# A change to a kernel

A Trainium2 kernel in Tile for eight cores. Each change is traced through the code before it is run; then its result is given, and at the end why.

## The inputs

From the reference program:

~~~python
D_MODEL = 1024
BATCH = 1
SEQ = 256
DEPTH = 1
DEC_BATCH = 1
DEC_SEQ = 1024
PAST_LEN = 128
SSD_WIDTH = D_MODEL
SSD_HEADDIM = 64
SSD_HEADS = SSD_WIDTH // SSD_HEADDIM
SSD_GROUPS = 2
SSD_HPG = SSD_HEADS // SSD_GROUPS
SSD_STATE = 128
SSD_CHUNK = 128
CONV_K = 5
CONV_CH = SSD_WIDTH + 2 * SSD_GROUPS * SSD_STATE
GLA_HEADS = 4
GLA_KEY = D_MODEL // 2
GLA_VAL = D_MODEL
GLA_DK = GLA_KEY // GLA_HEADS
GLA_DV = GLA_VAL // GLA_HEADS
GLA_LOWRANK = 16
GLA_GATE_NORM = 16.0
GLA_CHUNK = 64
MIX_WIDTH = SSD_WIDTH + GLA_VAL
IN_SIZES = (SSD_WIDTH, SSD_WIDTH, SSD_GROUPS * SSD_STATE, SSD_GROUPS * SSD_STATE, SSD_HEADS, SSD_HEADS,
            GLA_KEY, GLA_KEY, GLA_VAL, GLA_VAL, GLA_LOWRANK)
IN_PROJ = sum(IN_SIZES)
MEM_TOKENS = 256
MEM_HEADS = 4
MEM_HD = D_MODEL // MEM_HEADS
D_FF = 4 * D_MODEL
ALPHA = (2 * DEPTH) ** 0.25
BETA = (8 * DEPTH) ** -0.25
LN_EPS = 1e-5
RMS_EPS = 1e-5
kernel_name = "hybrid_ssd_gla_memory_encoder"
_first_inputs = setup_float32
~~~

The reference program's inputs, by name, type and shape, before any split over the cores:

~~~text
x_prompt: bfloat16 [1, 256, 1024]
x_sample: bfloat16 [1, 1024, 1024]
mem_prompt: bfloat16 [1, 256, 1024]
mem_sample: bfloat16 [1, 256, 1024]
w_in: bfloat16 [1, 1024, 5680]
conv_w: bfloat16 [1, 5, 1536]
conv_b: bfloat16 [1, 1536]
a_log_f: bfloat16 [1, 16]
a_log_b: bfloat16 [1, 16]
dt_bias_f: bfloat16 [1, 16]
dt_bias_b: bfloat16 [1, 16]
d_skip: bfloat16 [1, 16]
ssd_norm_g: bfloat16 [1, 1024]
w_gk_f: bfloat16 [1, 16, 512]
b_gk_f: bfloat16 [1, 512]
w_gk_b: bfloat16 [1, 16, 512]
b_gk_b: bfloat16 [1, 512]
gla_norm_g: bfloat16 [1, 256]
w_out: bfloat16 [1, 2048, 1024]
ln1_g: bfloat16 [1, 1024]
ln1_b: bfloat16 [1, 1024]
w_mq: bfloat16 [1, 1024, 1024]
w_mk: bfloat16 [1, 1024, 1024]
w_mv: bfloat16 [1, 1024, 1024]
w_mo: bfloat16 [1, 1024, 1024]
ln2_g: bfloat16 [1, 1024]
ln2_b: bfloat16 [1, 1024]
w_ff1: bfloat16 [1, 1024, 4096]
w_ff2: bfloat16 [1, 4096, 1024]
ln3_g: bfloat16 [1, 1024]
ln3_b: bfloat16 [1, 1024]
~~~

## The kernel

This version passes the check below. Parts that the changes do not touch are left out, as marked.

~~~python
import numpy as np
import ml_dtypes
from concourse import mybir
import concourse.bass as bass
BF = mybir.dt.bfloat16
F32 = mybir.dt.float32
AF = mybir.ActivationFunctionType
OP = mybir.AluOpType
PSUM = bass.MemoryType.PSUM
RG = [list(range(8))]
ALPHA = 2.0 ** 0.25
T = 1280
NCH = 10
NPART = 2
def input_shard_spec():
    return {}
def _consts():
    j = np.arange(128)[:, None].astype(np.float64)
    s = np.arange(128)[None, :].astype(np.float64)
    one = np.ones((128, 1))
    jc = j
    le = (j <= s) * 1.0
# ... lines 23 to 38 left out
def kernel(tc, ins, outs):
    nc = tc.nc
    P = {k: (v[0] if len(v.shape) > 0 else v) for k, v in ins.items()}
# ... lines 42 to 45 left out
    vpid = nc.vector.partition_id()
    gpid = nc.gpsimd.partition_id()
    apid = nc.scalar.partition_id()
    tpid = nc.tensor.partition_id()
    sS, pS, grpS = spid % 2, spid // 2, spid // 4
    sV, pV = vpid % 2, vpid // 2
    sG, pG = gpid % 2, gpid // 2
    sA = apid % 2
    def ds(start, n):
        return bass.ds(start, n)
    import contextlib
    es = contextlib.ExitStack()
    with es:
        keep = es.enter_context(tc.tile_pool(name="keep", bufs=1))
        wring = es.enter_context(tc.tile_pool(name="wring", bufs=4))
        cst = keep.tile([128, cpack.shape[1]], BF, name="cst")
        def C(n):
            o, w = coff[n]
            return cst[:, o:o + w]
        ident = C("ident")
        sendo = keep.tile([128, 4, 2, 2, 160], BF, name="sendo")
        sendy = keep.tile([128, 4, 2, 2, 160], BF, name="sendy")
        recvo = keep.tile([128, 8, 2, 160], BF, name="recvo")
        xres = keep.tile([128, 8, 160], BF, name="xres")
        eps = keep.tile([128, 1], F32, name="eps")
        nc.vector.memset(eps[:], 1e-5)
        prm = keep.tile([128, 56], F32, name="prm")
        R_LN = {1: (0, 8), 2: (16, 24), 3: (32, 40)}
        R_SSDG = 48
        np_, ns_ = 32 // NPART, 128 // NPART
        PT = np_ + ns_
        mixes = contextlib.ExitStack()
        with mixes:
            mx = mixes.enter_context(tc.tile_pool(name="mx", bufs=1))
            wk = mixes.enter_context(tc.tile_pool(name="wk", bufs=2))
            wcp = mixes.enter_context(tc.tile_pool(name="wcp", bufs=4))
            pmm = mixes.enter_context(tc.tile_pool(name="pmm", bufs=3, space=PSUM))
            ptp = mixes.enter_context(tc.tile_pool(name="ptp", bufs=2, space=PSUM))
            psm = mixes.enter_context(tc.tile_pool(name="psm", bufs=3, space=PSUM))
            wr = win.rearrange("(k p) n -> p k n", p=128)
            perm = keep.tile([128, 128], BF, name="perm")
            permd = nc.inline_tensor(np.concatenate([np.eye(128), np.eye(128)[::-1]], 0).astype(ml_dtypes.bfloat16), name="permd")
            NCK = 5
            xn = mx.tile([128, NCK, 1024], BF, name="xn", tag="xn")
            def load_x(c):
                if c == 0:
                    src = P["x_prompt"][ds(sS * 128, 128), :]
                else:
                    src = P["x_sample"][ds((c - 1) * 128 + sS * (7 - 2 * (c - 1)) * 128, 128), :]
                nc.sync.dma_start(out=xn[:, c, :], in_=src)
            nc.sync.dma_start(out=perm[:], in_=permd[ds(sS * 128, 128), :])
            load_x(0)
            w_t = mx.tile([128, 8, 304], BF, name="w_t", tag="wth")
            nc.sync.dma_start(out=w_t[:, :, 0:256], in_=wr[:, :, ds(3616 + pS * 256, 256)])
            nc.scalar.dma_start(out=w_t[:, :, 256:288], in_=wr[:, :, 2560:2592])
            nc.scalar.dma_start(out=w_t[:, :, 288:304], in_=wr[:, :, 5664:5680])
# ... lines 102 to 106 left out
            xh = mx.tile([4, 1024], BF, name="xh", tag="xh")
            for i in range(2):
                nc.sync.dma_start(out=xh[i:i + 1, :], in_=P["x_prompt"][ds(128 + i - sS * (1 + 2 * i), 1), :])
                nc.sync.dma_start(out=xh[2 + i:3 + i, :], in_=P["x_sample"][ds(512 + i - sS * (1 + 2 * i), 1), :])
            wc = {}
            def load_c(names, cols):
                t = wcp.tile([128, 8, 256], BF, name="wcs")
                o = 0
                for (st, n) in cols:
                    nc.sync.dma_start(out=t[:, :, o:o + n], in_=wr[:, :, ds(st, n)])
                    o += n
                for i, n in enumerate(names):
                    wc[n] = t[:, :, 128 * i:128 * i + 128]
            load_c(("k0", "q0"), ((3104 + pS * 128, 128), (2592 + pS * 128, 128)))
            wgk = mx.tile([17, 256], BF, name="wgk")
            dtb = mx.tile([128, 32], BF, name="dtb")
            alog = mx.tile([128, 32], BF, name="alog")
            fbw = mx.tile([17, 2, 128], BF, name="fbw")
            for d, (w, b) in enumerate((("w_gk_f", "b_gk_f"), ("w_gk_b", "b_gk_b"))):
                nc.gpsimd.dma_start(out=fbw[0:16, d, :], in_=P[w][:, ds(pG * 128, 128)])
                nc.gpsimd.dma_start(out=fbw[16:17, d, :], in_=P[b][ds(pG * 128, 128)].unsqueeze(0))
            for d, (b, a) in enumerate((("dt_bias_f", "a_log_f"), ("dt_bias_b", "a_log_b"))):
                nc.gpsimd.dma_start(out=dtb[:, 16 * d:16 * d + 16], in_=P[b].partition_broadcast(128))
                nc.gpsimd.dma_start(out=alog[:, 16 * d:16 * d + 16], in_=P[a].partition_broadcast(128))
            prow = mx.tile([26, 128], BF, name="prow")
            cwo = [pG * 256, pG * 256 + 128, 1024 + (gpid // 4) * 128, 1280 + (gpid // 4) * 128]
            for i in range(4):
                nc.gpsimd.dma_start(out=prow[5 * i:5 * i + 5, :], in_=P["conv_w"][:, ds(cwo[i], 128)])
            nc.gpsimd.dma_start(out=prow[20:22, :], in_=P["conv_b"][ds(cwo[0], 256)].rearrange("(a b) -> a b", b=128))
            for i in range(2, 4):
                nc.gpsimd.dma_start(out=prow[20 + i:21 + i, :], in_=P["conv_b"][ds(cwo[i], 128)].unsqueeze(0))
            nc.gpsimd.dma_start(out=prow[24:26, :], in_=P["gla_norm_g"].rearrange("(a b) -> a b", b=128))
            dsk = mx.tile([128, 16], BF, name="dsk")
            nc.gpsimd.dma_start(out=dsk[:], in_=P["d_skip"].partition_broadcast(128))
            prow2 = mx.tile([56, 128], BF, name="prow2")
            for i, n in enumerate(["ln1_g", "ln1_b", "ln2_g", "ln2_b", "ln3_g", "ln3_b", "ssd_norm_g"]):
                nc.gpsimd.dma_start(out=prow2[8 * i:8 * i + 8, :], in_=P[n].rearrange("(a b) -> a b", b=128))
            load_c(("x0", "x1"), ((1024 + pS * 256, 256),))
            load_c(("B0", "C0"), ((2048 + grpS * 128, 128), (2304 + grpS * 128, 128)))
# ... lines 146 to 148 left out
            def load_w(key, src, eng):
                t = wring.tile([128, 8, 1024], BF, name="wt")
                for q4 in range(4):
                    eng.dma_start(out=t[:, 2 * q4:2 * q4 + 2, :], in_=src[:, 2 * q4:2 * q4 + 2, :])
                ring[key] = t
            wo = P["w_out"].rearrange("(k p) n -> p k n", p=128)
            xrt = wring.tile([128, 8, 1024], BF, name="wt")
            xrecvG = xrt[:, 0:4, :].rearrange("p a (b f) -> p (a b) f", b=2)
            xrecvS = xrt[:, 4:8, :].rearrange("p a (b f) -> p (a b) f", b=2)
            load_w("wo0", wo[:, 0:8, :], nc.sync)
            load_w("wo1", wo[:, 8:16, :], nc.sync)
            load_w("mq", P["w_mq"].rearrange("(k p) n -> p k n", p=128), nc.sync)
            mn = []
            for m in range(2):
                t = wcp.tile([128, 2, 1024], BF, name="wcs")
                nc.sync.dma_start(out=t[:], in_=P["mem_prompt" if m == 0 else "mem_sample"].rearrange("(a p) n -> p a n", p=128))
                mn += [t[:, 0, :], t[:, 1, :]]
            XW = 648
            xT = keep.tile([128, 8, XW], BF, name="xT", tag="xT")
            nc.gpsimd.memset(sendo[:], 0.0)
            nc.gpsimd.memset(sendy[:], 0.0)
            nc.vector.memset(xT[:, :, 0:2], 0.0)
            nc.vector.memset(xT[:, :, 132:134], 0.0)
            v = mx.tile([128, NCK, 256], BF, name="v")
            dtr = mx.tile([128, NCK, 32], F32, name="dtr")
            lrT = mx.tile([32, NCK * 128], BF, name="lrT")
            nc.vector.memset(lrT[:], 1.0)
            sp = mx.tile([128, NCK, 256], BF, name="sp", tag="sp")
            def cs(c):
                return slice(c * 128, (c + 1) * 128)
            def xs_(c):
                o = 2 if c == 0 else 134 + (c - 1) * 128
                return slice(o, o + 128)
            def front_tp(c):
                tp = ptp.tile([128, 8, 128], BF, name="tp")
                for k in range(8):
                    nc.tensor.transpose(tp[:, k, :], xn[:, c, k * 128:(k + 1) * 128], perm[:])
                nc.vector.tensor_copy(xT[:, 0:5, xs_(c)], tp[:, 0:5, :])
                nc.scalar.copy(xT[:, 5:8, xs_(c)], tp[:, 5:8, :])
            def front_mm(c):
                pt = pmm.tile([128, 304], F32, name="mm")
                for k in range(8):
                    nc.tensor.matmul(pt[:], xT[:, k, xs_(c)], w_t[:, k, :], start=(k == 0), stop=(k == 7))
                lrt = wk.tile([128, 16], BF, name="lrt")
                nc.vector.tensor_copy(lrt[:], pt[:, 288:304])
                nc.vector.tensor_copy(dtr[:, c, :], pt[:, 256:288])
                nc.scalar.copy(v[:, c, :], pt[:, 0:256])
                return lrt
            def front_lr(c, lrt):
                tp2 = ptp.tile([128, 8, 128], BF, name="tp")
                nc.tensor.transpose(tp2[0:16, 0, :], lrt[:], ident)
                return nc.vector.tensor_copy(lrT[0:16, cs(c)], tp2[0:16, 0, :])
            with tc.manual_schedule(engines={mybir.EngineType.PE, mybir.EngineType.DVE, mybir.EngineType.Activation}):
                front_tp(0)
                front_tp(1)
                prev = None
                for c in range(NCK):
                    lrt = front_mm(c)
                    if c + 2 < NCK:
                        front_tp(c + 2)
                    if prev is not None:
                        front_lr(*prev)
                    prev = (c, lrt)
                lastf = front_lr(*prev)
            tp = ptp.tile([128, 8, 128], BF, name="tp")
# ... lines 214 to 217 left out
            XR = [(2, 0, 128), (134, 128, 512)]
            def proj(name, evac):
                for (x0, t0, n) in XR:
                    pm = pmm.tile([128, 512], F32, name="mm")
                    for k in range(8):
                        nc.tensor.matmul(pm[:, 0:n], wc[name][:, k, :], xT[:, k, x0:x0 + n], start=(k == 0), stop=(k == 7))
                    evac(pm[:, 0:n], t0, n)
            qT = mx.tile([128, 640], BF, name="qT", tag="qT")
            kT = mx.tile([128, 640], BF, name="kT", tag="kT")
            proj("k0", lambda ps, t0, n: nc.vector.tensor_copy(kT[:, t0:t0 + n], ps))
            proj("q0", lambda ps, t0, n: nc.vector.tensor_scalar(out=qT[:, t0:t0 + n], in0=ps, scalar1=128.0 ** -0.5, scalar2=None, op0=OP.mult))
            tp = ptp.tile([128, 8, 128], BF, name="tp")
            nc.tensor.transpose(tp[:, 0, 0:26], prow[:], ident[0:26, 0:26])
            cwb = mx.tile([128, 26], F32, name="cwb")
            nc.vector.tensor_copy(cwb[:], tp[:, 0, 0:26])
            cwf = mx.tile([128, 4, 5], F32, name="cwf")
            for k in range(5):
                nc.vector.tensor_copy(cwf[:, :, k:k + 1], cwb[:, 0:20].rearrange("p (i k) -> p i k", k=5)[:, :, ds(k + sV * (4 - 2 * k), 1)])
            dg = mx.tile([128, 20, 128], BF, name="dg", tag="dg")
# ... lines 237 to 240 left out
            dskf = mx.tile([128, 2], F32, name="dskf")
            for h2 in range(2):
                nc.vector.tensor_copy(dskf[64 * h2:64 * h2 + 64, :], dsk[64 * h2:64 * h2 + 64, :].rearrange("p (q t h) -> p q t h", t=2, h=2)[:, ds(pV, 1), :, h2:h2 + 1].rearrange("p q t h -> p (q t h)"))
            diagD = mx.tile([128, 2, 128], BF, name="diagD")
# ... lines 245 to 249 left out
            for c in range(NCK):
                pg = psm.tile([128, 256], F32, name="sm")
                nc.tensor.matmul(pg[:], lrT[0:17, cs(c)], wgk[:], start=True, stop=True)
                nc.scalar.activation(sp[:, c, :], pg[:], AF.Softplus, scale=-1.0)
            dts = mx.tile([128, NCK, 32], F32, name="dts")
            nc.vector.tensor_tensor(out=dtr[:], in0=dtr[:], in1=dtb[:].unsqueeze(1).broadcast_to((128, NCK, 32)), op=OP.add)
            lsp = nc.scalar.activation(dts[:], dtr[:], AF.Softplus)
            aneg = mx.tile([128, 32], F32, name="aneg")
            with tc.issue_after(lsp.ins):
                nc.scalar.activation(aneg[:], alog[:], AF.Exp)
            dt8 = mx.tile([128, NCK, 8], F32, name="dt8")
            an8 = mx.tile([128, 8], F32, name="an8")
# ... lines 262 to 265 left out
            a8 = mx.tile([128, NCK, 8], F32, name="a8")
            nc.vector.scalar_tensor_tensor(out=a8[:], in0=dt8[:], scalar=-1.0, in1=an8[:].unsqueeze(1).broadcast_to((128, NCK, 8)), op0=OP.mult, op1=OP.mult)
            a8b = mx.tile([128, 8, NCK], BF, name="a8b")
# ... lines 269 to 274 left out
            pd = psm.tile([128, 2, 8, NCK], F32, name="sm")
            nc.tensor.matmul(pd[:, 0, 0:4, :].rearrange("p d c -> p (d c)"), C("gt"), aA, start=True, stop=True)
            nc.tensor.matmul(pd[:, 0, 4:8, :].rearrange("p d c -> p (d c)"), C("lt"), aB, start=True, stop=True)
            nc.tensor.matmul(pd[:, 1].rearrange("p d c -> p (d c)"), C("ones"), a8b[:].rearrange("p d c -> p (d c)"), start=True, stop=True)
            dec = mx.tile([128, 2, 8, NCK], F32, name="dec")
            nc.scalar.activation(dec[:], pd[:], AF.Exp)
            Eall = mx.tile([128, NCK, 4, 128], BF, name="Eall")
            Call = mx.tile([128, 8, 4, 128], BF, name="Call")
            for c in range(NCK):
                am = wk.tile([128, 8, 128], BF, name="am")
                for i8 in range(8):
                    eng = nc.gpsimd if i8 % 3 == 2 else nc.vector
                    eng.tensor_scalar(out=am[:, i8, :], in0=C("gt") if i8 < 4 else C("lt"), scalar1=a8[:, c, i8:i8 + 1], scalar2=1.0, op0=OP.mult, op1=OP.mult)
                pe = psm.tile([128, 4, 128], F32, name="sm")
                for h in range(4):
                    nc.tensor.matmul(pe[:, h, :], am[:, h, :], C("le"), start=True, stop=False)
                    nc.tensor.matmul(pe[:, h, :], am[:, 4 + h, :], C("ge"), start=False, stop=True)
                nc.scalar.activation(Eall[:, c], pe[:], AF.Exp)
                for d in range(2):
                    if d == 0 and c <= 1:
                        continue
                    pa = psm.tile([128, 4, 128], F32, name="sm")
                    for h in range(4):
                        nc.tensor.matmul(pa[:, h, :], a8b[:, 4 * d + h, c:c + 1].broadcast_to((128, 128)), C("le") if d == 0 else C("ge"), start=True, stop=True)
                    nc.scalar.activation(Call[:, c if d else 3 + c], pa[:], AF.Exp)
            qt = mx.tile([128, NCK, 2, 128], BF, name="qt")
            kt = mx.tile([128, NCK, 2, 128], BF, name="kt")
            gsc = mx.tile([128, NCK, 4], F32, name="gsc")
            ktok = mx.tile([128, NCK, 2, 128], BF, name="ktok")
            for c in range(NCK):
                pS_ = psm.tile([128, 2, 130], F32, name="sm")
                nc.tensor.matmul(pS_[:, 0, :], sp[:, c, 0:128], C("lec"), start=True, stop=True)
                nc.tensor.matmul(pS_[:, 1, :], sp[:, c, 128:256], C("gec"), start=True, stop=True)
                eq = wk.tile([128, 2, 128], BF, name="eq")
                ek = wk.tile([128, 2, 128], BF, name="ek")
# ... lines 310 to 314 left out
                tp = ptp.tile([128, 8, 128], BF, name="tp")
# ... lines 316 to 318 left out
            hp = mx.tile([128, 8, 256], BF, name="hp")
            gsx = mx.tile([128, NCK, 2], F32, name="gsx")
            nc.vector.tensor_tensor(out=gsx[:, 0:4, 0], in0=gsc[:, 0:4, 1], in1=gsc[:, 1:5, 0], op=OP.mult)
            nc.vector.tensor_tensor(out=gsx[:, 1:5, 1], in0=gsc[:, 1:5, 3], in1=gsc[:, 0:4, 2], op=OP.mult)
            xsG = mx.tile([128, 512], BF, name="xsG")
            xsS = mx.tile([128, 512], BF, name="xsS")
            xrG = mx.tile([128, 512], BF, name="xrG", tag="xh")
            xrS = mx.tile([128, 512], BF, name="xrS")
            def exchange(dst, src):
                with tc.collective(replica_groups=RG, shared_outs=[dst], sems=1) as cc:
                    (rs,) = cc.sems
                    inc = cc.remote_dma_broadcast_einops(dst, src[:], remote_sem=rs, repeat="R P F -> S P R F")
                    cc.wait_inc(rs, inc, acquire=[dst])
            for (c0, c1, q) in ((0, 1, 0), (1, 5, 1)):
                u = None
                for c in range(c0, c1):
                    pu = psm.tile([128, 256], F32, name="sm")
                    nc.tensor.matmul(pu[:], ktok[:, c, 0, :], v[:, c, :], start=True, stop=True)
                    un = wk.tile([128, 256], F32, name="uA", tag="u")
                    if u is None:
                        nc.vector.tensor_copy(un[:], pu[:])
                    else:
                        nc.vector.scalar_tensor_tensor(out=un[:], in0=u[:], scalar=gsx[:, c - 1, 0:1], in1=pu[:], op0=OP.mult, op1=OP.add)
                    u = un
                    if c == c1 - 1:
                        nc.scalar.activation(xsG[:, q * 256:(q + 1) * 256], u[:], AF.Copy, scale=gsc[:, c, 1:2])
                    else:
                        nc.scalar.activation(hp[:, 4 + c, :], u[:], AF.Copy, scale=gsx[:, c, 0:1])
            exchange(xrecvG, xsG)
            CT = {}
            for i, n in enumerate(("x0", "x1", "B0", "C0")):
                cb = mx.tile([128, XW], BF, name="cb%d" % (i % 2), tag="cb%d" % (i % 2))
                for hh in range(2):
                    pm = pmm.tile([128, 512], F32, name="mm")
# ... lines 353 to 355 left out
                CT[n] = mx.tile([128, 640], BF, name="ct_" + n)
                for (o, t0, nn) in ((0, 0, 128), (132, 128, 512)):
                    pm = pmm.tile([128, 512], F32, name="mm")
# ... lines 359 to 361 left out
            wx = mx.tile([128, NCK, 16], F32, name="wx")
            nc.vector.tensor_copy(wx[:, :, 0:8], dt8[:])
            nc.vector.tensor_tensor(out=wx[:, :, 8:16], in0=dt8[:], in1=dec[:, 0].rearrange("p d c -> p c d"), op=OP.mult)
            xw = mx.tile([128, NCK, 16, 64], BF, name="xw", tag="xn")
            Bt = mx.tile([128, NCK, 128], BF, name="Bt")
            hin = mx.tile([128, NCK, 2, 256], BF, name="hin", tag="wth")
            for c in range(NCK):
                tp = ptp.tile([128, 8, 128], BF, name="tp")
# ... lines 370 to 372 left out
                xt_ = wk.tile([128, 2, 128], BF, name="xt_")
                nc.scalar.copy(xt_[:], tp[:, 0:2, :])
                for kd, eng, xsrc in ((1, nc.vector, tp[:, 0:2, :]), (0, nc.gpsimd, xt_[:])):
                    eng.tensor_tensor(out=xw[:, c, 8 * kd:8 * kd + 8, :].rearrange("p (k h) d -> p k h d", h=4),
                                      in0=xsrc.rearrange("p t (h d) -> p (t h) d", h=2).unsqueeze(1).broadcast_to((128, 2, 4, 64)),
                                      in1=wx[:, c, 8 * kd:8 * kd + 8].rearrange("p (k h) -> p k h", h=4).unsqueeze(3).broadcast_to((128, 2, 4, 64)), op=OP.mult)
                nc.scalar.copy(Bt[:, c, :], tp[:, 2, :])
            def bdec(c, d):
                return dec[:, 1, 4 * d:4 * d + 4, c:c + 1].broadcast_to((128, 4, 64))
            def st_mm(c, d):
                pu = psm.tile([128, 256], F32, name="sm")
                nc.tensor.matmul(pu[:], Bt[:, c, :], xw[:, c, 8 + 4 * d:12 + 4 * d, :].rearrange("p h d -> p (h d)"), start=True, stop=True)
                return pu
            def r4(ap):
                return ap.rearrange("p (h d) -> p h d", h=4)
            for (c0, c1, q) in ((0, 1, 0), (1, 5, 1)):
                u = None
                for c in range(c0, c1):
                    pu = st_mm(c, 0)
                    last = c == c1 - 1
                    un = wk.tile([128, 256], F32, name="wA", tag="w")
                    if u is None:
                        nc.vector.tensor_copy(un[:], pu[:])
                    else:
                        nc.vector.tensor_tensor(out=r4(un[:]), in0=r4(u[:]), in1=bdec(c, 0), op=OP.mult)
                        nc.vector.tensor_tensor(out=un[:], in0=un[:], in1=pu[:], op=OP.add)
                    u = un
                    nc.scalar.copy(xsS[:, q * 256:(q + 1) * 256] if last else hin[:, c + 1, 0, :], u[:])
            exchange(xrecvS, xsS)
            tp = ptp.tile([128, 8, 128], BF, name="tp")
            nc.tensor.transpose(tp[:, 0, 0:56], prow2[:], ident[0:56, 0:56])
            nc.vector.tensor_copy(prm[:], tp[:, 0, 0:56])
            loc = mx.tile([128, 3, 256], BF, name="loc")
            u = None
            for c in (4, 3, 2):
                pu = st_mm(c, 1)
                un = wk.tile([128, 256], F32, name="wB", tag="w")
                if u is None:
                    nc.vector.tensor_copy(un[:], pu[:])
                else:
                    nc.vector.tensor_tensor(out=r4(un[:]), in0=r4(u[:]), in1=bdec(c, 1), op=OP.mult)
                    nc.vector.tensor_tensor(out=un[:], in0=un[:], in1=pu[:], op=OP.add)
                u = un
                nc.scalar.copy(loc[:, c - 2, :], u[:])
            dB = mx.tile([128, NCK, 4], F32, name="dB")
# ... lines 418 to 421 left out
            zs = mx.tile([128, 2, 640], BF, name="zs", tag="sp")
            gs = mx.tile([128, 2, 640], BF, name="gs")
            for t in range(2):
                proj("g%d" % t, lambda ps, t0, n: silus.append(nc.scalar.activation(gs[:, t, t0:t0 + n], ps, AF.Silu)))
                nc.gpsimd.tensor_scalar(out=gs[:, t, :], in0=gs[:, t, :], scalar1=cwb[:, 24 + t:25 + t], scalar2=1.0, op0=OP.mult, op1=OP.mult)
            for t in range(2):
                proj("z%d" % t, lambda ps, t0, n: silus.append(nc.scalar.activation(zs[:, t, t0:t0 + n], ps, AF.Silu)))
            with tc.issue_after(silus[-1].ins), tc.high_priority():
                nc.scalar.preload_act_table_set("natural_log_exp_and_others")
            G = mx.tile([128, NCK, 4, 128], BF, name="G")
            for c in range(NCK):
                pc = psm.tile([128, 128], F32, name="sm")
                nc.tensor.matmul(pc[:], CT["B0"][:, cs(c)], CT["C0"][:, cs(c)], start=True, stop=True)
                pfb = wk.tile([128, 2, 128], BF, name="pfb")
                nc.vector.tensor_tensor(out=pfb[:, 0, :], in0=pc[:], in1=C("le"), op=OP.mult)
                nc.vector.tensor_tensor(out=pfb[:, 1, :], in0=pc[:], in1=C("ge"), op=OP.mult)
                for d in range(2):
                    nc.vector.tensor_tensor(out=G[:, c] if d == 0 else Eall[:, c], in0=Eall[:, c], in1=pfb[:, d, :].unsqueeze(1).broadcast_to((128, 4, 128)), op=OP.mult)
                    if d == 0 and c <= 1:
                        continue
                    nc.gpsimd.tensor_tensor(out=Call[:, c if d else 3 + c], in0=Call[:, c if d else 3 + c], in1=CT["C0"][:, cs(c)].unsqueeze(1).broadcast_to((128, 4, 128)), op=OP.mult)
            x2z = mx.tile([128, NCK, 128], BF, name="x2z", tag="kT")
            nc.gpsimd.memset(x2z[:], 0.0)
            x1m = mx.tile([128, NCK, 128], BF, name="x1m", tag="qT")
            for c in range(NCK):
                x1 = psm.tile([128, 128], F32, name="sm")
                x2 = psm.tile([128, 64], F32, name="sm")
                q0, k0, q1, k1 = qt[:, c, 0, :], kt[:, c, 0, :], qt[:, c, 1, :], kt[:, c, 1, :]
                nc.tensor.matmul(x1[0:64, :], k0[:, 0:64], q0, start=True, stop=True)
                nc.tensor.matmul(x1[64:128, 64:128], k0[:, 64:128], q0[:, 64:128], start=True, stop=True)
                nc.tensor.matmul(x1[64:128, 0:64], k1[:, 64:128], q1[:, 0:64], start=True, stop=True)
                nc.tensor.matmul(x2[64:128, :], k1[:, 64:128], q1[:, 64:128], start=True, stop=True)
                nc.tensor.matmul(x2[0:64, :], k1[:, 0:64], q1[:, 0:64], start=True, stop=True)
                nc.vector.tensor_tensor(out=x1m[:, c, :], in0=x1[:], in1=C("m1"), op=OP.mult)
                nc.vector.tensor_tensor(out=x2z[0:64, c, 0:64], in0=x2[0:64, :], in1=C("m2")[0:64, :], op=OP.mult)
                nc.vector.tensor_tensor(out=x2z[64:128, c, 64:128], in0=x2[64:128, :], in1=C("m2")[64:128, :], op=OP.mult)
            def pick(dst, src):
                nc.vector.tensor_copy(dst[:], src[:, ds(pV * 2 + 1 - sV, 1), :].rearrange("p a f -> p (a f)"))
            pick(xrG, xrecvG)
            for (c0, c1, q) in ((0, 1, 0), (1, 5, 1)):
                u = None
                for c in range(c1 - 1, c0 - 1, -1):
                    if u is None:
                        nc.scalar.activation(hp[:, c, :], xrG[:, q * 256:(q + 1) * 256], AF.Copy, scale=gsc[:, c, 2:3])
                    else:
                        nc.scalar.activation(hp[:, c, :], u[:], AF.Copy, scale=gsx[:, c + 1, 1:2])
                    if c == c0:
                        break
                    pu = psm.tile([128, 256], F32, name="sm")
                    nc.tensor.matmul(pu[:], ktok[:, c, 1, :], v[:, c, :], start=True, stop=True)
                    un = wk.tile([128, 256], F32, name="uB", tag="u")
                    if u is None:
                        nc.vector.scalar_tensor_tensor(out=un[:], in0=xrG[:, q * 256:(q + 1) * 256], scalar=gsc[:, c, 2:3], in1=pu[:], op0=OP.mult, op1=OP.add)
                    else:
                        nc.vector.scalar_tensor_tensor(out=un[:], in0=u[:], scalar=gsx[:, c + 1, 1:2], in1=pu[:], op0=OP.mult, op1=OP.add)
                    u = un
            with tc.high_priority():
                pick(xrS, xrecvS)
                for c in (3, 2, 1):
                    for h in range(4):
                        nc.vector.scalar_tensor_tensor(out=hin[:, c, 1, 64 * h:64 * h + 64], in0=xrS[:, 256 + 64 * h:320 + 64 * h], scalar=dB[:, c, h:h + 1], in1=loc[:, c - 1, 64 * h:64 * h + 64], op0=OP.mult, op1=OP.add)
            def hst(c, d, h):
                if d == 1 and c == 0:
                    return xrS[:, 64 * h:64 * h + 64]
                if d == 1 and c == 4:
                    return xrS[:, 256 + 64 * h:320 + 64 * h]
                return hin[:, c, d, 64 * h:64 * h + 64]
            memT = []
            for m in range(4):
                if m % 2 == 0:
                    mt = wcp.tile([128, 8, 256], BF, name="wcs")
                memT.append(mt[:, :, 128 * (m % 2):128 * (m % 2) + 128])
                tp = ptp.tile([128, 8, 128], BF, name="tp")
# ... lines 495 to 497 left out
            wm = wcp.tile([128, 8, 256], BF, name="wcs")
            nc.sync.dma_start(out=wm[:, :, 0:128], in_=P["w_mk"].rearrange("(k p) n -> p k n", p=128)[:, :, ds(spid * 128, 128)])
            nc.sync.dma_start(out=wm[:, :, 128:256], in_=P["w_mv"].rearrange("(k p) n -> p k n", p=128)[:, :, ds(spid * 128, 128)])
            kvs = wcp.tile([128, 1024], BF, name="kvs", tag="wcs")
            pk = pmm.tile([128, 512], F32, name="mm")
            pv = pmm.tile([128, 512], F32, name="mm")
# ... lines 504 to 507 left out
                    nc.tensor.matmul(pv[:, m * 128:(m + 1) * 128], memT[m][:, k, :], wm[:, k, 128:256], start=(k == 0), stop=(k == 7))
            nc.scalar.copy(kvs[:, 0:512], pk[:])
            nc.scalar.copy(kvs[:, 512:1024], pv[:])
            kva = wring.tile([128, 8, 1024], BF, name="kva", tag="wt")
            with tc.collective(replica_groups=RG, shared_outs=[kva[:]], sems=1) as cc:
                (rs,) = cc.sems
                inc = cc.remote_dma_broadcast_einops(kva[:], kvs[:], remote_sem=rs, repeat="R P F -> S P R F")
                cc.wait_inc(rs, inc, acquire=[kva[:]])
            def sput(blk, c, src, mul):
                sb, blk = (sendy, blk) if blk < 2 else (sendo, blk - 2)
                if c == 0:
                    dst = sb[:, :, ds(sV, 1), blk, :].rearrange("p j e (h t) -> p (j e) h t", h=NPART)[:, :, :, ns_:PT]
                    f = lambda a: a.rearrange("p (r h t) -> p r h t", r=4, h=NPART)
                else:
                    dst = sb[:, c - 1, ds(sV, 1), blk, :].rearrange("p e (h t) -> p (e h) t", h=NPART)[:, :, 0:ns_]
                    f = lambda a: a.rearrange("p (h t) -> p h t", h=NPART)
                nc.vector.tensor_tensor(out=dst, in0=f(src), in1=f(mul), op=OP.mult)
            oT = mx.tile([128, 2, 640], BF, name="oT", tag="dg")
            grs = mx.tile([128, 640], BF, name="grs", tag="cb0")
            osqs = {}
            def gla_norm(c):
                pq = psm.tile([128, 128], F32, name="sm")
                for t in range(2):
                    nc.tensor.matmul(pq[:], C("o256"), osqs[c][:, t, :], start=(t == 0), stop=(t == 1))
                gl = wk.tile([128, 128], F32, name="gl")
                nc.scalar.activation(gl[:], pq[:], AF.Ln, bias=eps[:])
                nc.scalar.activation(grs[:, cs(c)], gl[:], AF.Exp, scale=-0.5)
                for t in range(2):
                    sput(2 + t, c, oT[:, t, cs(c)], grs[:, cs(c)])
            for c in range(NCK):
                po = pmm.tile([128, 2, 128], F32, name="mm")
                for t in range(2):
                    ts_ = slice(128 * t, 128 * t + 128)
                    nc.tensor.matmul(po[:, t, :], v[:, c, ts_], x2z[:, c, :], start=True, stop=False)
                    nc.tensor.matmul(po[:, t, :], v[:, c, ts_], x1m[:, c, :], start=False, stop=False)
                    if c > 1:
                        nc.tensor.matmul(po[:, t, :], hp[:, 3 + c, ts_], qt[:, c, 0, :], start=False, stop=False)
                    nc.tensor.matmul(po[:, t, :], hp[:, c, ts_], qt[:, c, 1, :], start=False, stop=True)
                osqs[c] = osq = wk.tile([128, 2, 128], BF, name="osq")
                nc.scalar.activation(osq[:], po[:], AF.Square)
# ... lines 548 to 550 left out
            gla_norm(NCK - 1)
            with tc.collective(replica_groups=RG, shared_outs=[recvo[:]], sems=1) as cc:
                (rs,) = cc.sems
                inc = cc.remote_dma_broadcast_einops(recvo[:].rearrange("p r b t -> p r (b t)"), sendo[:].rearrange("p j e b t -> p (j e) (b t)"), remote_sem=rs, rearrange="R P S F -> S P R F")
                cc.wait_inc(rs, inc, acquire=[recvo[:]])
            for c in range(NCK):
                for t in range(2):
                    py = psm.tile([128, 128], F32, name="sm")
                    nc.tensor.matmul(py[:], diagD[:, t, :], CT["x%d" % t][:, cs(c)], start=True, stop=False, skip_group_check=True)
                    for h2 in range(2):
                        h = 2 * t + h2
# ... lines 562 to 569 left out
        recvb = keep.tile([128, 8, 2, 160], BF, name="recvb", tag="xT")
        with tc.collective(replica_groups=RG, shared_outs=[recvb[:]], sems=1) as cc:
            (rs,) = cc.sems
            inc = cc.remote_dma_broadcast_einops(recvb[:].rearrange("p r b t -> p r (b t)"), sendy[:].rearrange("p j e b t -> p (j e) (b t)"), remote_sem=rs, rearrange="R P S F -> S P R F")
            cc.wait_inc(rs, inc, acquire=[recvb[:]])
        tk = es.enter_context(tc.tile_pool(name="tk", bufs=1))
        tw = es.enter_context(tc.tile_pool(name="tw", bufs=2))
        pm_ = es.enter_context(tc.tile_pool(name="pm", bufs=4, space=PSUM))
        pb_ = es.enter_context(tc.tile_pool(name="pb", bufs=1, space=PSUM))
        ptt = es.enter_context(tc.tile_pool(name="ptt", bufs=2, space=PSUM))
        wr2 = es.enter_context(tc.tile_pool(name="wr2", bufs=3))
# ... lines 581 to 584 left out
        def load_x2(key, src):
            t = wr2.tile([128, 8, 1024], BF, name="wx")
            for q4 in range(4):
                nc.sync.dma_start(out=t[:, 2 * q4:2 * q4 + 2, :], in_=src[:, 2 * q4:2 * q4 + 2, :])
            ring[key] = t
# ... lines 590 to 593 left out
        def rsq(out, in_):
            lnv = tw.tile(list(out.shape), F32, name="lnv")
            nc.scalar.activation(lnv[:], in_, AF.Ln, bias=eps[:])
            nc.scalar.activation(out, lnv[:], AF.Exp, scale=-0.5)
        def ln_stats(hb, sq):
            ps = ptt.tile([128, 2, PT], F32, name="st", tag="tp")
            for k in range(8):
                nc.tensor.matmul(ps[:, 0, :], C("o1024"), hb[:, k, :], start=(k == 0), stop=(k == 7))
            for k in range(8):
                nc.tensor.matmul(ps[:, 1, :], C("o1024"), sq[:, k, :], start=(k == 0), stop=(k == 7))
            return ps
        def ln_apply(ps, hb, li, out):
            m2 = tw.tile([128, PT], F32, name="m2")
            nc.scalar.activation(m2[:], ps[:, 0, :], AF.Square)
            mu = tw.tile([128, PT], BF, name="mu")
            nc.vector.tensor_copy(mu[:], ps[:, 0, :])
            var = tw.tile([128, PT], F32, name="var")
            nc.vector.tensor_tensor(out=var[:], in0=ps[:, 1, :], in1=m2[:], op=OP.subtract)
            rstd = tw.tile([128, PT], BF, name="rstd")
            rsq(rstd[:], var[:])
            t = tw.tile([128, 8, PT], BF, name="lnt")
# ... lines 615 to 625 left out
        def residual(ps, prev, hb, sq, g, w=4):
            ms = slice(w * g, w * g + w)
            nc.vector.scalar_tensor_tensor(out=hb[:, ms, :], in0=prev[:, ms], scalar=ALPHA, in1=ps[:], op0=OP.mult, op1=OP.add)
            nc.scalar.activation(sq[:, ms, :], hb[:, ms, :], AF.Square)
        def hbsq():
            return tw.tile([128, 8, PT], BF, name="hb"), tw.tile([128, 8, PT], BF, name="sq")
        def cols(pt_):
            return slice(pt_ * PT, (pt_ + 1) * PT)
        def rcv(buf, eng_s, pt_):
            return buf[:].rearrange("p (q e) b t -> p q e b t", e=2)[:, :, ds(eng_s, 1), :, cols(pt_)].rearrange("p q e b t -> p q (e b) t")
        ogt = {}
        with tc.manual_schedule(engines={mybir.EngineType.PE}):
            acc = {}
            for pt_ in range(NPART):
                mixo = tw.tile([128, 4, 2, PT], BF, name="mixo")
                nc.gpsimd.tensor_copy(mixo[:], rcv(recvo, sG, pt_))
                for g in range(2):
                    acc[pt_, g] = pm_.tile([128, 4, PT], F32, name="mm")
# ... lines 644 to 647 left out
            for pt_ in range(NPART):
                ysq = tw.tile([128, 4, 2, PT], BF, name="sq")
                nc.scalar.activation(ysq[:], rcv(recvb, sA, pt_), AF.Square)
                pn = ptt.tile([128, 2, PT], F32, name="pn", tag="tp")
# ... lines 652 to 654 left out
                rs_ = tw.tile([128, 2, PT], BF, name="rs_")
                rsq(rs_[:], pn[:])
                mix = tw.tile([128, 4, 2, PT], BF, name="mix")
# ... lines 658 to 661 left out
            def wo_y(pt_, g, hb, sq):
                for m in range(4 * g, 4 * g + 4):
                    for k in range(8):
                        nc.tensor.matmul(acc[pt_, g][:, m % 4, :], ring["wo0"][:, k, m * 128:(m + 1) * 128], mixy[pt_][:, k // 2, k % 2, :], start=False, stop=(k == 7), skip_group_check=True)
                residual(acc[pt_, g], xres[:, :, cols(pt_)], hb, sq, g)
            X1, X2 = {}, {}
            for pt_ in range(NPART):
                X1[pt_] = tk.tile([128, 8, PT], BF, name="x1_%d" % pt_)
                X2[pt_] = tk.tile([128, 8, PT], BF, name="x2_%d" % pt_)
            H = {pt_: hbsq() for pt_ in range(NPART)}
# ... lines 672 to 679 left out
            QM, PE_, OT = {}, {}, {}
            def mq(pt_):
                x1 = X1[pt_]
                QM[pt_] = qm = tw.tile([128, 8, PT], BF, name="qm")
                for g in range(2):
                    ps = pm_.tile([128, 4, PT], F32, name="mm")
                    for m in range(4 * g, 4 * g + 4):
                        for k in range(8):
                            nc.tensor.matmul(ps[:, m % 4, :], ring["mq"][:, k, m * 128:(m + 1) * 128], x1[:, k, :], start=(k == 0), stop=(k == 7))
                    if g:
                        nc.scalar.activation(qm[:, 4 * g:4 * g + 4, :], ps[:], AF.Copy, scale=1.0 / 16)
                    else:
                        nc.vector.tensor_scalar(out=qm[:, 4 * g:4 * g + 4, :], in0=ps[:], scalar1=1.0 / 16, scalar2=None, op0=OP.mult)
            groups = ((0, ns_, 2), (ns_, np_, 0))
            def scores(pt_):
                qm = QM[pt_]
                sc = pb_.tile([128, 4, 256], F32, name="sc")
# ... lines 697 to 700 left out
                mxv = tw.tile([PT, 4], F32, name="mxv")
                sm = tw.tile([PT, 4], F32, name="sm")
                PE_[pt_] = pe = tw.tile([PT, 4, 256], BF, name="pe")
                ri = tw.tile([PT, 4], F32, name="ri")
# ... lines 705 to 712 left out
            def pvmm(pt_):
                pe = PE_[pt_]
                pT = tw.tile([128, 8, PT], BF, name="pT")
                OT[pt_] = oT = tw.tile([128, 8, PT], BF, name="oT")
                tp = ptt.tile([128, 8, 128], BF, name="tp")
# ... lines 718 to 723 left out
                for g in range(2):
                    po = pm_.tile([128, 4, PT], F32, name="mm")
# ... lines 726 to 730 left out
                    if g:
                        nc.vector.tensor_copy(oT[:, 4 * g:4 * g + 4, :], po[:])
                    else:
                        nc.scalar.copy(oT[:, 4 * g:4 * g + 4, :], po[:])
            def mo(pt_, g, hb, sq):
                ps = pm_.tile([128, 4, PT], F32, name="mm")
                for m in range(4 * g, 4 * g + 4):
                    for k in range(8):
                        nc.tensor.matmul(ps[:, m % 4, :], ring["mo"][:, k, m * 128:(m + 1) * 128], OT[pt_][:, k, :], start=(k == 0), stop=(k == 7))
                residual(ps, X1[pt_], hb, sq, g)
# ... lines 741 to 745 left out
            H = {pt_: hbsq() for pt_ in range(NPART)}
# ... lines 747 to 760 left out
            HT = {pt_: tk.tile([128, 32, PT], BF, name="ht_%d" % pt_) for pt_ in range(NPART)}
            def ff1(i, pt_):
                for g in range(2):
                    ps = pm_.tile([128, 4, PT], F32, name="mm")
                    for m in range(4 * g, 4 * g + 4):
                        for k in range(8):
                            nc.tensor.matmul(ps[:, m % 4, :], ring["f1_%d" % i][:, k, m * 128:(m + 1) * 128], X2[pt_][:, k, :], start=(k == 0), stop=(k == 7))
                    rl = tw.tile([128, 4, PT], BF, name="rl")
                    nc.scalar.activation(rl[:], ps[:], AF.Relu)
                    nc.vector.tensor_tensor(out=HT[pt_][:, 8 * i + 4 * g:8 * i + 4 * g + 4, :], in0=rl[:], in1=rl[:], op=OP.mult)
# ... lines 771 to 774 left out
            for i in range(2, 4):
                for pt_ in range(NPART):
                    ff1(i, pt_)
            def ff2(pt_, g, hb, sq):
                ps = pm_.tile([128, 2, PT], F32, name="mm")
                for m in range(2 * g, 2 * g + 2):
                    for k in range(32):
                        nc.tensor.matmul(ps[:, m % 2, :], ring["f2_%d" % (k // 8)][:, k % 8, m * 128:(m + 1) * 128], HT[pt_][:, k, :], start=(k == 0), stop=(k == 31))
                residual(ps, X2[pt_], hb, sq, g, 2)
            X3 = {}
            def ln3(pt_, hb, sq):
                st = ln_stats(hb, sq)
                X3[pt_] = x3 = tw.tile([128, 2, 8, PT], BF, name="x3")
                ln_apply(st, hb, 3, x3[:, 0])
                nc.vector.tensor_copy(x3[:, 1, :, 0:ns_], x3[:, 0, :, 0:ns_][:, :, ::-1])
                nc.vector.tensor_copy(x3[:, 1, :, ns_:PT], x3[:, 0, :, ns_:PT][:, :, ::-1])
            def tail(pt_):
                tp = ptt.tile([128, 8, 128], BF, name="tp")
                for k in range(8):
                    nc.tensor.transpose(tp[0:PT, k, :], X3[pt_][:, ds(tpid % 2, 1), k, :].rearrange("p e t -> p (e t)"), ident)
                ot = tw.tile([PT, 1024], BF, name="ot")
                nc.vector.tensor_copy(ot[:, 0:512], tp[0:PT, 0:4].rearrange("p a b -> p (a b)"))
                nc.scalar.copy(ot[:, 512:1024], tp[0:PT, 4:8].rearrange("p a b -> p (a b)"))
                og = wring.tile([PT, 8, 1024], BF, name="og", tag="wt") if pt_ == 0 else wr2.tile([PT, 8, 1024], BF, name="og", tag="wx")
                with tc.collective(replica_groups=RG, shared_outs=[og[:]], sems=1) as cc:
                    (rs,) = cc.sems
                    inc = cc.remote_dma_broadcast_einops(og[:], ot[:], remote_sem=rs, repeat="R P F -> S P R F")
                    cc.wait_inc(rs, inc, acquire=[og[:]])
                ogv = og[:].rearrange("p (j e) n -> p j e n", e=2)
                for o, r0, nt, L, eng in ((1, 0, ns_, 512, nc.sync), (0, ns_, np_, 128, nc.scalar)):
                    dv = outs[o][0].rearrange("(e j h t) n -> e j h t n", e=2, j=4, h=NPART)
                    eng.dma_start(out=dv[0, :, pt_].rearrange("j t n -> t j n"), in_=ogv[r0:r0 + nt, :, 0, :])
                    eng.dma_start(out=dv[1, :, NPART - 1 - pt_][::-1].rearrange("j t n -> t j n"), in_=ogv[r0:r0 + nt, :, 1, :])
            H = {pt_: hbsq() for pt_ in range(NPART)}
            for g in range(4):
# ... lines 810 to 819 left out
~~~

## The check

Each version is built for the chip and then run in the instruction-level simulator with its race detector on. The run must end, and the outputs must be finite and agree with the reference within bounds. A version can fail by a data race, a semaphore race, a deadlock, NaN or inf, wrong values, a read of memory that it has not written, or a refusal by the build. The simulator fills memory that was never written with NaN and refuses most reads of bytes that still belong to an earlier tile. Tile gives a tile its slot at its first write; tiles of one tag take their slots in the order in which the code first writes them, while other ready work may be reordered; a deadlock over slots is found when the kernel is built.

## Change 1, to the kernel above

~~~diff
--- before.py
+++ after.py
@@ -2,6 +2,7 @@
 import ml_dtypes
 from concourse import mybir
 import concourse.bass as bass
+from concourse.replica_groups import get_cc_xor_peer_info
 BF = mybir.dt.bfloat16
 F32 = mybir.dt.float32
 AF = mybir.ActivationFunctionType
@@ -53,6 +54,17 @@
     sA = apid % 2
     def ds(start, n):
         return bass.ds(start, n)
+    def p2p(dst, src, to_rank0, total):
+        with tc.collective(replica_groups=RG, shared_outs=[dst(0)], sems=1, alternate_barrier_sems=True) as cc:
+            (rs,) = cc.sems
+            for arm in tc.SwitchCoreId([mybir.EngineType.Pool], n=256):
+                rank = arm.logical % 8
+                peer = get_cc_xor_peer_info(arm.logical, rank if to_rank0 else 1, node_id_4=arm.node_id_4)
+                cc.remote_dma(dst(rank), src, remote_sem=rs, pid=peer.peer_pid, routing_id=peer.peer_routing_id, dma_engine_mask=peer.peer_dma_mask)
+                if to_rank0 and rank == 0:
+                    cc.wait_inc(rs, total, acquire=[dst(None)])
+            if not to_rank0:
+                cc.wait_inc(rs, total, acquire=[dst(None)])
     import contextlib
     es = contextlib.ExitStack()
     with es:
@@ -152,9 +164,7 @@
                     eng.dma_start(out=t[:, 2 * q4:2 * q4 + 2, :], in_=src[:, 2 * q4:2 * q4 + 2, :])
                 ring[key] = t
             wo = P["w_out"].rearrange("(k p) n -> p k n", p=128)
-            xrt = wring.tile([128, 8, 1024], BF, name="wt")
-            xrecvG = xrt[:, 0:4, :].rearrange("p a (b f) -> p (a b) f", b=2)
-            xrecvS = xrt[:, 4:8, :].rearrange("p a (b f) -> p (a b) f", b=2)
+            kva = wring.tile([128, 8, 1024], BF, name="kva", tag="wt")
             load_w("wo0", wo[:, 0:8, :], nc.sync)
             load_w("wo1", wo[:, 8:16, :], nc.sync)
             load_w("mq", P["w_mq"].rearrange("(k p) n -> p k n", p=128), nc.sync)
@@ -324,11 +334,6 @@
             xsS = mx.tile([128, 512], BF, name="xsS")
             xrG = mx.tile([128, 512], BF, name="xrG", tag="xh")
             xrS = mx.tile([128, 512], BF, name="xrS")
-            def exchange(dst, src):
-                with tc.collective(replica_groups=RG, shared_outs=[dst], sems=1) as cc:
-                    (rs,) = cc.sems
-                    inc = cc.remote_dma_broadcast_einops(dst, src[:], remote_sem=rs, repeat="R P F -> S P R F")
-                    cc.wait_inc(rs, inc, acquire=[dst])
             for (c0, c1, q) in ((0, 1, 0), (1, 5, 1)):
                 u = None
                 for c in range(c0, c1):
@@ -344,7 +349,7 @@
                         nc.scalar.activation(xsG[:, q * 256:(q + 1) * 256], u[:], AF.Copy, scale=gsc[:, c, 1:2])
                     else:
                         nc.scalar.activation(hp[:, 4 + c, :], u[:], AF.Copy, scale=gsx[:, c, 0:1])
-            exchange(xrecvG, xsG)
+            p2p(lambda r: xrG[:], xsG[:], False, 16)
             CT = {}
             for i, n in enumerate(("x0", "x1", "B0", "C0")):
                 cb = mx.tile([128, XW], BF, name="cb%d" % (i % 2), tag="cb%d" % (i % 2))
@@ -398,7 +403,7 @@
                         nc.vector.tensor_tensor(out=un[:], in0=un[:], in1=pu[:], op=OP.add)
                     u = un
                     nc.scalar.copy(xsS[:, q * 256:(q + 1) * 256] if last else hin[:, c + 1, 0, :], u[:])
-            exchange(xrecvS, xsS)
+            p2p(lambda r: xrS[:], xsS[:], False, 16)
             tp = ptp.tile([128, 8, 128], BF, name="tp")
             nc.tensor.transpose(tp[:, 0, 0:56], prow2[:], ident[0:56, 0:56])
             nc.vector.tensor_copy(prm[:], tp[:, 0, 0:56])
@@ -455,9 +460,6 @@
                 nc.vector.tensor_tensor(out=x1m[:, c, :], in0=x1[:], in1=C("m1"), op=OP.mult)
                 nc.vector.tensor_tensor(out=x2z[0:64, c, 0:64], in0=x2[0:64, :], in1=C("m2")[0:64, :], op=OP.mult)
                 nc.vector.tensor_tensor(out=x2z[64:128, c, 64:128], in0=x2[64:128, :], in1=C("m2")[64:128, :], op=OP.mult)
-            def pick(dst, src):
-                nc.vector.tensor_copy(dst[:], src[:, ds(pV * 2 + 1 - sV, 1), :].rearrange("p a f -> p (a f)"))
-            pick(xrG, xrecvG)
             for (c0, c1, q) in ((0, 1, 0), (1, 5, 1)):
                 u = None
                 for c in range(c1 - 1, c0 - 1, -1):
@@ -476,7 +478,6 @@
                         nc.vector.scalar_tensor_tensor(out=un[:], in0=u[:], scalar=gsx[:, c + 1, 1:2], in1=pu[:], op0=OP.mult, op1=OP.add)
                     u = un
             with tc.high_priority():
-                pick(xrS, xrecvS)
                 for c in (3, 2, 1):
                     for h in range(4):
                         nc.vector.scalar_tensor_tensor(out=hin[:, c, 1, 64 * h:64 * h + 64], in0=xrS[:, 256 + 64 * h:320 + 64 * h], scalar=dB[:, c, h:h + 1], in1=loc[:, c - 1, 64 * h:64 * h + 64], op0=OP.mult, op1=OP.add)
@@ -508,7 +509,6 @@
                     nc.tensor.matmul(pv[:, m * 128:(m + 1) * 128], memT[m][:, k, :], wm[:, k, 128:256], start=(k == 0), stop=(k == 7))
             nc.scalar.copy(kvs[:, 0:512], pk[:])
             nc.scalar.copy(kvs[:, 512:1024], pv[:])
-            kva = wring.tile([128, 8, 1024], BF, name="kva", tag="wt")
             with tc.collective(replica_groups=RG, shared_outs=[kva[:]], sems=1) as cc:
                 (rs,) = cc.sems
                 inc = cc.remote_dma_broadcast_einops(kva[:], kvs[:], remote_sem=rs, repeat="R P F -> S P R F")
@@ -782,6 +782,10 @@
                         nc.tensor.matmul(ps[:, m % 2, :], ring["f2_%d" % (k // 8)][:, k % 8, m * 128:(m + 1) * 128], HT[pt_][:, k, :], start=(k == 0), stop=(k == 31))
                 residual(ps, X2[pt_], hb, sq, g, 2)
             X3 = {}
+            OG = {}
+            for pt_ in range(NPART):
+                OG[pt_] = (wring if pt_ == 0 else wr2).tile([PT, 8, 1024], BF, name="og", tag="wt" if pt_ == 0 else "wx")
+                nc.gpsimd.memset(OG[pt_][:], 0.0)
             def ln3(pt_, hb, sq):
                 st = ln_stats(hb, sq)
                 X3[pt_] = x3 = tw.tile([128, 2, 8, PT], BF, name="x3")
@@ -795,11 +799,8 @@
                 ot = tw.tile([PT, 1024], BF, name="ot")
                 nc.vector.tensor_copy(ot[:, 0:512], tp[0:PT, 0:4].rearrange("p a b -> p (a b)"))
                 nc.scalar.copy(ot[:, 512:1024], tp[0:PT, 4:8].rearrange("p a b -> p (a b)"))
-                og = wring.tile([PT, 8, 1024], BF, name="og", tag="wt") if pt_ == 0 else wr2.tile([PT, 8, 1024], BF, name="og", tag="wx")
-                with tc.collective(replica_groups=RG, shared_outs=[og[:]], sems=1) as cc:
-                    (rs,) = cc.sems
-                    inc = cc.remote_dma_broadcast_einops(og[:], ot[:], remote_sem=rs, repeat="R P F -> S P R F")
-                    cc.wait_inc(rs, inc, acquire=[og[:]])
+                og = OG[pt_]
+                p2p(lambda r: og[:] if r is None else og[:, r, :], ot[:], True, 96)
                 ogv = og[:].rearrange("p (j e) n -> p j e n", e=2)
                 for o, r0, nt, L, eng in ((1, 0, ns_, 512, nc.sync), (0, ns_, np_, 128, nc.scalar)):
                     dv = outs[o][0].rearrange("(e j h t) n -> e j h t n", e=2, j=4, h=NPART)
~~~

### Trace

1. The hunks in order.
 - An import of `get_cc_xor_peer_info`.
 - `p2p`: one collective, one semaphore `rs`, a 256-arm switch on Pool, one `remote_dma` per arm, and a wait of `total`.
 - `xrt` and its two views go; `kva` (tag `wt`, 16 KiB per partition) is named in that place.
 - `exchange` goes; `xrG` and `xrS` [128, 512] become remote destinations, with a wait of 16 each.
 - Both `pick` copies go.
 - The later `kva` allocation goes.
 - `OG[0]` (tag `wt`) and `OG[1]` (tag `wx`) are named before `ff2` and memset on Pool.
 - `tail` sends `ot` to rank 0 only, into `og[:, r, :]`, with a wait of 96.

2. Does the exchange select the same data as before? `pick` read slot `pV * 2 + 1 - sV`. Rank 0 gives 0+1-0 = 1, rank 1 gives 0, rank 4 gives 5, rank 7 gives 6. That is rank xor 1. With `to_rank0` False the call passes 1 as the xor distance, and the source is the same `xsG[:]` or `xsS[:]`. Shape [128, 512] meets [128, 512], in the same column order q*256. The values agree.

3. Who writes `xrG` before it is read? The first reader is `hp[:, c, :], xrG[:, q * 256:(q + 1) * 256]`, and later `in0=xrG[...]`. The writer is the peer's `remote_dma`, followed locally by `cc.wait_inc(rs, total, acquire=[dst(None)])`, where `dst(None)` is `xrG[:]`. This call is outside the switch, so every core makes it. `xrS` has the same form before the `hin` loop and `hst`. The acquired range is the whole tile, so both reads follow the wait.

4. Can the peer write `xrG` while `xh` still owns the slot? They share tag `xh` in `mx`, bufs=1. Formerly the first write to `xrG` was a local VectorE copy; now it is remote. `shared_outs=[dst(0)]` names `xrG[:]`, the same declaration that protected `xrecvG`, which had remote first writes too. The peer's readiness therefore covers the release of `xh`, whose readers fall in omitted lines before the exchange. `xrS` has a tag of its own.

5. Is 16 right for the pair? One arm runs per core and issues one `remote_dma`; each core has exactly one sender, its xor-1 peer. The Trainium skill says a DMA's semaphore reaches 16 only when all participating engines' data has landed. One sender and a wait of 16 are consistent.

6. Can a fast rank spoil a slow rank's barrier? The old broadcast could finish only after all eight ranks had sent. Now a pair can finish G while another pair is still entering it, and then announce readiness for S. `alternate_barrier_sems=True` gives successive barriers different semaphores. A rank cannot leave S's barrier until the slow rank has announced S, which its Pool does after its G. So a lead of one collective is all that can arise between G and S. Whether the following broadcast for `kva`, without the flag, uses a semaphore distinct from S's is not printed. This remains a risk without a proven fault.

7. `wt` slots, bufs=4. Before: `xrt`, `wo0`, `wo1`, `mq`, with `kva` fifth, in `xrt`'s slot. Now `kva`'s handle exists early, but its first write is still the broadcast after `kvs`. First writes are `wo0`, `wo1`, `mq`, then `kva`: four tiles in four slots, none waiting on another. Moving the `tile()` call changes nothing, because the slot comes with the first write.

8. `OG` slots. The memsets are written after all `ff1` calls and before `ff2`. `OG[0]` needs a `wt` slot and `OG[1]` a `wx` slot. If that `wx` slot still holds an `f2` tile, the memset waits for `ff2` matmuls. Those read `HT` and `ring`; `residual` runs on VectorE and ScalarE, so `ff2` needs nothing from the memset. `ln_apply` is partly omitted, but in `ln3` it follows that half's `ff2`. No printed line closes a cycle; the exact loads in each ring are omitted. Pool memset into SBUF is a legal operand.

9. Is the memset ordered before remote writes on rank 0? Only `dst(0)` = `og[:, 0, :]` is named in `shared_outs`, while senders also write slices 1 to 7. Could slice 5 arrive early? One memset covers all eight slices, slice 0 included, so readiness of slice 0 entails completion of the entire memset. After it nothing else writes the tile locally. That closes the narrow declaration.

10. Does rank 0 acquire everything it outputs? Its arm calls `wait_inc(..., acquire=[dst(None)])` with `og[:]`. The eight destinations are `og[:, 0, :]` to `og[:, 7, :]`, shape [80, 1024], against `ot` [80, 1024]. The xor distance equals the rank, so rank 5 reaches 5 xor 5 = 0, and rank 0 reaches itself. Slot order equals the old broadcast's rank order, so `ogv` is unchanged on rank 0.

11. Is 96 right? Eight senders at 16 each would be 128. If all posted 16, a wait of 96 could be met by any six senders: two slices might still be in flight, a semaphore race. But each transfer carries `dma_engine_mask=peer.peer_dma_mask`, which differs by peer. Four peers at 16 and four at 8 give 64 + 32 = 96; eight at 12 give 96 too. The Trainium skill describes an increment per participating engine, with SWDGE normally posting all 16, and does not say what a masked remote transfer posts. The total cannot be formed from printed lines. The sum is hard-coded, which fits counts that vary by peer.

12. What do ranks 1 to 7 output? They wait for nothing, and their `og` holds zeros from the memset, so the output DMAs read written memory and produce finite zeros. If each core's output is compared, that is wrong values; if only rank 0's is taken, it is harmless. The printed check does not tell. The explicit zeroing only makes sense with rank 0 as the result holder.

13. Is a source overwritten while in flight? `xsG` and `xsS` have no later writer. `ot` is in `tw` with bufs=2, used for `pt_` 0 and 1 only, so neither slot is rewritten after its send.

14. Weighing. Data routing, slots, memset order and acquire ranges close. The open places are 96 against 128 (C) and zeros on ranks 1 to 7 (F), neither certain from printed lines. The riskiest new access is the read of `og` on rank 0, which rests on `cc.wait_inc(rs, total, acquire=[dst(None)])` with 96. A narrow pass is forecast, with a semaphore race the leading alternative.

Verdict before the run: it passes the check (chance of passing: 56 in 100).

### Result

The version passed the check.

## Why change 1 passed

A near version read memory that it had not written, or went out of bounds:

~~~text
concourse.bass_interp.WorkerFailure: Worker process crashed during simulation: 5 (exit code 1)
Worker 5 raised RuntimeError: Attempt to read data for sbuf tensor og_4161 (id: 247) accessed memory that's potentially conflicting with
- wt_2092 (line 162, id: 150)
~~~

From that version to this one:

~~~diff
--- before.py
+++ after.py
@@ -783,4 +783,8 @@
                 residual(ps, X2[pt_], hb, sq, g, 2)
             X3 = {}
+            OG = {}
+            for pt_ in range(NPART):
+                OG[pt_] = (wring if pt_ == 0 else wr2).tile([PT, 8, 1024], BF, name="og", tag="wt" if pt_ == 0 else "wx")
+                nc.gpsimd.memset(OG[pt_][:], 0.0)
             def ln3(pt_, hb, sq):
                 st = ln_stats(hb, sq)
@@ -796,5 +800,5 @@
                 nc.vector.tensor_copy(ot[:, 0:512], tp[0:PT, 0:4].rearrange("p a b -> p (a b)"))
                 nc.scalar.copy(ot[:, 512:1024], tp[0:PT, 4:8].rearrange("p a b -> p (a b)"))
-                og = wring.tile([PT, 8, 1024], BF, name="og", tag="wt") if pt_ == 0 else wr2.tile([PT, 8, 1024], BF, name="og", tag="wx")
+                og = OG[pt_]
                 p2p(lambda r: og[:] if r is None else og[:, r, :], ot[:], True, 96)
                 ogv = og[:].rearrange("p (j e) n -> p j e n", e=2)
~~~

The easiest place to break is `og` on ranks 1 to 7. `tail` now pushes every `ot` to rank 0 only, yet every core still runs the output DMAs that read `ogv`. On those seven cores no transfer fills `og`; the only real write is `nc.gpsimd.memset(OG[pt_][:], 0.0)`. It covers all of [80, 8, 1024], so the tile takes over its slot and the DMAs read zeros.

The near version lacks that memset and names `og` inside `tail`. Its run stopped on worker 5, where a read of `og_4161` met bytes of `wt_2092`. By the hunk headers, line 162 is the `tile()` call in `load_w`, and `og` for `pt_ == 0` shares its tag `wt`. The deciding rule comes from the check and the message: most reads of bytes that still belong to an earlier tile are refused, this one among them.

In the kernel before the change, the broadcast filled all eight slices of `og` on every core, so no memset was needed.

On rank 0 the memset must not land after a peer's data. `shared_outs=[dst(0)]` names slice 0, which the same single memset writes, so readiness covers all eight slices. There, `acquire=[dst(None)]` makes the output reads wait for 96. The makeup of 96 is not printed; the pass fits it. That ranks 1 to 7 may return zeros also follows from the pass only. Nothing here was run on a chip.

The trace in hindsight. Steps 9 and 12 hold the decisive points: one memset covers all eight slices, and seven ranks "read written memory". The trace did not rank this as the main risk.

Step 12 is false in "They wait for nothing": the 96 announced in rank 0's arm is padded in the other arms, so their output reads after the join wait for it too. Its "only makes sense with rank 0 as the result holder" agrees with the pass but misses what the memset is for: without it, worker 5 reads another tile's bytes.

Step 11's splits (4×16 + 4×8, 8×12) are guesses. The pass settles its doubt, and those of steps 6 and 12, for this checker only. Steps 4 and 8 rest partly on left-out lines.

To carry over. When a broadcast becomes a send to one rank, check on each other rank that a local write still fills the receive tile before any read all ranks share, and that it is ordered before the peers' sends.
